# A change to a kernel

A Trainium2 kernel in Tile. Each change is traced through the code before it is run; then its result is given, and at the end why.

## The inputs

From the reference program:

~~~python
D_MODEL = 1024
BATCH = 1
SEQ = 1024
DEPTH = 1
N_META = 16
EPS = 1e-6
D_FF = 2816
CHUNK = 64
A_DK = 128
A_DV = 128
A_HEADS = D_MODEL // A_DV
A_CONV = 4
A_WK = A_HEADS * A_DK
A_WV = A_HEADS * A_DV
B_N = 64
B_HEADS = D_MODEL // B_N
B_W = B_HEADS * B_N
W_LORA = 64
AA_LORA = 64
G_LORA = 160
B_GN_EPS = B_N * 1e-5
B_COLS = 3 * B_W + W_LORA + AA_LORA + G_LORA
IN_SIZES = (A_WK, A_WK, A_WV, A_WV, A_HEADS, A_HEADS, B_COLS, D_MODEL, D_MODEL)
IN_TOTAL = sum(IN_SIZES)
kernel_name = "meta_macaron_deltanet_rwkv7_hybrid"
_drawn_inputs = setup_inputs
def setup_inputs(seed: int = 0) -> dict:
    key = jax.random.key(seed)
    ks = jax.random.split(key, 32)
    f32 = jnp.float32
    def nrm(k, shape, scale):
        return jax.random.normal(k, shape, f32) * scale
    def gain(k, shape):
        return 1.0 + 0.02 * jax.random.normal(k, shape, f32)
    dt = jnp.exp(jax.random.uniform(ks[8], (DEPTH, A_HEADS), f32, np.log(1e-3), np.log(1e-1)))
    return {
        "x": nrm(ks[0], (BATCH, SEQ, D_MODEL), 1.0),
        "meta_tokens": nrm(ks[1], (N_META, D_MODEL), 1.0),
        "ffn1_norm": gain(ks[2], (DEPTH, D_MODEL)),
        "ffn1_w_gu": nrm(ks[3], (DEPTH, D_MODEL, 2 * D_FF), D_MODEL ** -0.5),
        "ffn1_w_down": nrm(ks[4], (DEPTH, D_FF, D_MODEL), D_FF ** -0.5),
        "mix_norm": gain(ks[5], (DEPTH, D_MODEL)),
        "w_in": nrm(ks[6], (DEPTH, D_MODEL, IN_TOTAL), D_MODEL ** -0.5),
        "a_conv_w": nrm(ks[7], (DEPTH, A_CONV, 2 * A_WK + A_WV), A_CONV ** -0.5),
        "a_log_rate": jnp.log(jax.random.uniform(ks[9], (DEPTH, A_HEADS), f32, 1.0, 16.0)),
        "a_dt_bias": dt + jnp.log(-jnp.expm1(-dt)),
        "a_out_norm": gain(ks[10], (DEPTH, A_DV)),
        "b_shift_mu": jax.random.uniform(ks[11], (DEPTH, B_COLS), f32, 0.0, 1.0),
        "b_w0": jax.random.uniform(ks[12], (DEPTH, B_W), f32, -6.5, -1.5),
        "b_w_up": nrm(ks[13], (DEPTH, W_LORA, B_W), 0.5 * W_LORA ** -0.5),
        "b_a0": nrm(ks[14], (DEPTH, B_W), 0.1),
        "b_a_up": nrm(ks[15], (DEPTH, AA_LORA, B_W), AA_LORA ** -0.5),
        "b_g_up": nrm(ks[16], (DEPTH, G_LORA, B_W), G_LORA ** -0.5),
        "b_k_k": 0.85 + 0.05 * jax.random.normal(ks[17], (DEPTH, B_W), f32),
        "b_k_a": 1.0 + 0.05 * jax.random.normal(ks[18], (DEPTH, B_W), f32),
        "b_r_k": nrm(ks[19], (DEPTH, B_HEADS, B_N), 0.1),
        "b_ln_gain": gain(ks[20], (DEPTH, B_W)),
        "b_ln_bias": nrm(ks[21], (DEPTH, B_W), 0.02),
        "w_out": nrm(ks[22], (DEPTH, D_MODEL, D_MODEL), D_MODEL ** -0.5),
        "ffn2_norm": gain(ks[23], (DEPTH, D_MODEL)),
        "ffn2_w_gu": nrm(ks[24], (DEPTH, D_MODEL, 2 * D_FF), D_MODEL ** -0.5),
        "ffn2_w_down": nrm(ks[25], (DEPTH, D_FF, D_MODEL), D_FF ** -0.5),
        "final_norm": gain(ks[26], (D_MODEL,)),
    }
def setup_inputs(seed=0):
    import zlib
    import numpy as np
    out = dict(_drawn_inputs(seed))
    spreads = {}
    factors = {'ffn1_norm': 5.68,
     'mix_norm': 3.77,
     'a_out_norm': 30.28,
     'b_w_up': 8.0,
     'b_a0': 6.094,
     'b_k_k': 151.496,
     'b_k_a': 4.226,
     'b_ln_gain': 200.0,
     'b_ln_bias': 200.0,
     'ffn2_norm': 23.717,
     'final_norm': 22.074}
    for name, (base, spread) in spreads.items():
        noise = np.random.default_rng([zlib.crc32(name.encode()), seed]).standard_normal(out[name].shape)
        drawn = base * np.exp(spread * noise) if base else spread * noise
        out[name] = __import__('jax').numpy.asarray(drawn.astype(out[name].dtype))
    for name, factor in factors.items():
        out[name] = (out[name] * factor).astype(out[name].dtype)
    return out
~~~

## The kernel

This version passes the check below. Parts that the changes do not touch are left out, as marked.

~~~python
import math
from contextlib import ExitStack
import numpy as np
import concourse.bass as bass
import concourse.tile as tile
from concourse import mybir
F32 = mybir.dt.float32
F32R = mybir.dt.float32r
AF = mybir.ActivationFunctionType
ALU = mybir.AluOpType
P = 128
D = 1024
KD = D // P
NMETA = 16
SEQ = 1024
T = NMETA + SEQ
DFF = 2816
NF = DFF // P
GROUPS = [6, 6, 5, 5]
SEGS = [(0, 528, 16), (528, 512, 0)]
FULL = 512
CB = 64
NCB = FULL // CB
CA = 128
NCA = FULL // CA
NPAIR = NCB // 2
NBLK = 4 * (2 * NPAIR + NCA)
CDEC = math.exp(-0.5)
EPS = 1e-6
NJ = 8
WB = 2
AHEAD = 1
S1 = 3
HK = KD // 2
HF = NF // 2
NTMP = 8
PK = {}
# ... lines 38 to 43 left out
NPK = _c
CK = {}
# ... lines 46 to 50 left out
NCK = _c
NSB = CK["rsA"][0]
def shape_constants():
    c = np.zeros((P, NCK), np.float32)
    def put(name, a):
        o, w = CK[name]
        c[: a.shape[0], o : o + w] = a
    r = np.arange(P)
    put("ones", np.ones((P, P)))
    put("ident", np.eye(P))
    blk = (r[:, None] // 64 == r[None, :] // 64).astype(np.float32)
    put("bd", blk)
    put("cmat", np.eye(P) - blk / 64.0)
    i = r[:, None] % 64
    t = np.arange(64)[None, :]
    put("mB", np.concatenate([(i < t), (i <= t)], 1).astype(np.float32))
    put("mA", np.where(r[:, None] <= r[None, :], 0.0, -1e30))
    im = np.arange(64)[:, None] % 32
    put("mBm", (im < np.arange(16)[None, :]).astype(np.float32))
    rs = np.ones(528)
    rs[0] = 0
    rs[16::64] = 0
    put("rsB", np.tile(rs, (P, 1)))
# ... lines 74 to 76 left out
    put("rsA", np.tile(rs, (P, 1)))
# ... lines 78 to 85 left out
def build(tc, nc, a):
    ctx = ExitStack()
    with ctx:
        g = K()
        g.tc, g.nc, g.a = tc, nc, a
        nc.scalar.preload_act_table_set("natural_log_exp_and_others")
        const = ctx.enter_context(tc.tile_pool(name="const", bufs=1))
        wp = ctx.enter_context(tc.tile_pool(name="wp", bufs=2))
        dram = ctx.enter_context(tc.tile_pool(name="dram", bufs=1, space=bass.MemoryType.DRAM))
        g.mmctx = ctx.enter_context(ExitStack())
        main_banks(g, 2, 3, 8)
        g.const, g.wp, g.dram = const, wp, dram
        g.ck = const.tile([P, NSB], F32, name="ck")
        nc.gpsimd.dma_start(g.ck[:, :P], a["ck"][:, :P])
        g.pk = const.tile([P, NPK], F32, name="pk")
        nc.gpsimd.dma_start(g.pk, a["pk"])
        def pv(n):
            o, w = PK[n]
            return g.pk[:, o : o + w]
        nc.vector.tensor_scalar(pv("omu"), pv("mu"), -1.0, 1.0, op0=ALU.mult, op1=ALU.add)
        nc.vector.tensor_scalar(pv("oka"), pv("ka"), -1.0, 1.0, op0=ALU.mult, op1=ALU.add)
        for n in ("w0", "a0"):
            nc.vector.tensor_scalar(pv(n), pv(n), -1.0, None, op0=ALU.mult)
        g.C = lambda n: g.ck[:, CK[n][0] : CK[n][0] + CK[n][1]]
        g.V = lambda n, i=0: g.pk[:, PK[n][0] + i : PK[n][0] + i + 1]
        hdr = [dram.tile([KD, P, sn], F32, name=f"hdr{s}") for s, (_, sn, _) in enumerate(SEGS)]
        mdr = [dram.tile([NJ, P, FULL], F32, name=f"mdr{s}") for s in range(2)]
        g.hdr, g.mdr = hdr, mdr
        g.sdr = dram.tile([NJ, 2, P, P], F32, name="sdr")
        g.gdr = [dram.tile([NJ, FULL], F32, name=f"gdr{s}") for s in range(2)]
        g.rdr = dram.tile([P, FULL], F32, name="rdr")
        g.h2dr = dram.tile([KD, P, FULL], F32, name="h2dr")
        g.h3dr = dram.tile([KD, P, FULL], F32, name="h3dr")
        g.hid = dram.tile([NF, P, T], F32, name="hid")
        g.worder, g.wready, g.wfetched, g.wused = list(weight_order()), [], 0, 0
        ffn1(g)
        middle(g)
        ffn2(g)
def split(g, src, hi, lo):
    g.nc.scalar.activation(hi, src, AF.Copy)
    g.nc.vector.tensor_tensor(lo, src, hi.bitcast(F32), op=ALU.subtract)
LORA = (56, 57, 58)
USES = {"segment": LORA, "new_b": (48, 40, 32), "new_a": (8, 0, 16), "gates": (24, 59, 67)}
def schedule():
    last = 2 * NJ - 1
    yield "segment", 0
    for act in ("new_b", "new_a", "operands", "inverses"):
        yield act, 0
    for it in range(last + 1):
        if it == NJ - 1:
# ... lines 136 to 140 left out
        for act in order.split():
            if act == "segment":
                yield act, 1
            elif act[-1] == "+":
                yield act[:-1], it + 1
            else:
                yield act, it
REGULAR = "merge_blocks new_b+ new_a+ chains operands+ inverses+ gates finish"
SWITCH = "gates segment new_b+ new_a+ merge_blocks operands+ chains finish inverses+"
FINAL = "gates merge_blocks chains fill finish"
def weight_order():
    def down_order(n):
        f = 0
        for G in GROUPS:
            for _ in range(2 if f + G == NF else 1):
                for m in range(KD):
                    yield f"wdn{n}", (m, slice(None), slice(f, f + G)), G
            f += G
    def tiles(cts, j=0):
        for ct in cts:
            yield "win", (ct + j % NJ,), KD
    yield from down_order(1)
    for act, it in schedule():
        yield from tiles(USES.get(act, ()), 0 if act == "segment" else it)
    for _ in range(2):
        for m in range(KD):
            yield "wout", (m,), KD
    yield from down_order(2)
def fetchw(g):
    name, idx, kk = g.worder[g.wfetched]
    g.wfetched += 1
    raw = g.wp.tile([P, KD, P], F32, name="wraw", tag="wraw", bufs=2)
    g.nc.sync.dma_start(raw[:, :kk, :], g.a[name][idx])
    w = g.wp.tile([P, 2, KD, P], F32R, name="w", tag="w", bufs=WB)
    split(g, raw[:, :kk, :], w[:, 0, :kk, :], w[:, 1, :kk, :])
    g.wready.append((name, idx, w))
def loadw(g, name, *idx):
    while g.wfetched < min(g.wused + 1 + AHEAD, len(g.worder)):
        fetchw(g)
    g.wused += 1
    n, i, w = g.wready.pop(0)
    assert (n, i) == (name, idx)
    return w
def main_banks(g, w, n, banks=6):
    g.mmctx.close()
    g.mmw = w
    pool = lambda name, bufs: g.mmctx.enter_context(
        g.tc.tile_pool(name=name, bufs=bufs, space=bass.MemoryType.PSUM, reuse_waits="tile"))
    g.mm = pool("mm", n)
    g.mx = pool("mx", banks - n * w)
def mm_tile(g, name, n=512):
    t = g.mm.tile([P, 512 * g.mmw], F32, name=name, tag="mm")
    o = 512 - n // 2 if n > 512 else 0
    return t[:, o : o + n]
def mm3(g, ps, w, kk, rhs):
    n = 3 * kk
    i = 0
    for k in range(kk):
        hi, lo = rhs(k)
        for l, r in ((w[:, 0, k, :], hi), (w[:, 0, k, :], lo), (w[:, 1, k, :], hi)):
            g.nc.tensor.matmul(ps, lhsT=l, rhs=r, start=i == 0, stop=i == n - 1)
            i += 1
class Rms:
    def __init__(self, g, sq, n, add_on=None):
        self.g, self.sq, self.n, self.acc, self.k = g, sq, n, None, 0
        self.eng = add_on or g.nc.vector
    def square(self, src):
        t = self.sq()
        self.g.nc.scalar.activation(t[:, : self.n], src, AF.Square)
        return t
    def add(self, src):
        t = self.square(src)
        if self.acc is not None:
            nxt = self.sq()
            self.eng.tensor_tensor(nxt[:, : self.n], self.acc[:, : self.n], t[:, : self.n], op=ALU.add)
            t = nxt
        self.acc = t
    def finish(self, out, last=None):
        g, nc = self.g, self.g.nc
        ts = [self.acc] + ([] if last is None else [self.square(last)])
        for c0, cn in halves(self.n):
            ps = g.mx.tile([P, 512], F32, name="nps", tag="mx")
            for i, t in enumerate(ts):
                nc.tensor.matmul(ps[:, :cn], lhsT=g.C("ones"), rhs=t[:, c0 : c0 + cn],
                                 start=i == 0, stop=i == len(ts) - 1)
            o = out[:, c0 : c0 + cn]
            nc.scalar.activation(o, ps[:, :cn], AF.Ln, bias=g.V("eps"), scale=1.0 / D)
            nc.scalar.activation(o, o, AF.Exp, scale=-0.5)
def rstd(g, sp, src, n, on_pe):
    nc = g.nc
    rs = sp.tile([P, n], F32, name="nrs", tag="nrs", bufs=2)
    sq = lambda: sp.tile([P, n], F32, name="nsq", tag="nsq", bufs=3)
    if on_pe:
        ps = [g.mx.tile([P, 512], F32, name="nps", tag="mx")[:, :cn] for _, cn in halves(n)]
        for k in range(KD):
            t = sq()
            nc.scalar.activation(t, src(k), AF.Square)
            for p, (c0, cn) in zip(ps, halves(n)):
                nc.tensor.matmul(p, lhsT=g.C("ones"), rhs=t[:, c0 : c0 + cn], start=k == 0, stop=k == KD - 1)
# ... lines 240 to 243 left out
    else:
        r = Rms(g, sq, n, nc.gpsimd)
        for k in range(KD):
            r.add(src(k))
        r.finish(rs)
    return rs
def first_half(g, sp, hs, gname, n, b, on_pe):
    src = lambda k: hs[k][:, :n]
    rs = rstd(g, sp, src, n, on_pe)
    for k in range(KD):
        g.nc.vector.scalar_tensor_tensor(src(k), src(k), g.V(gname, k), rs, op0=ALU.mult, op1=ALU.mult)
        bk = b["21" if k >= HK else "11"][:, k % HK]
        split(g, src(k), bk[:, 0, :], bk[:, 1, :])
def second_half(g, sp, hs, gname, n, b, on_pe):
    nc = g.nc
    src = lambda k: hs[k][:, n : 2 * n]
    rs = rstd(g, sp, src, n, on_pe)
    def put(name, k, x):
        split(g, x, b[name][:, k, 0, :], b[name][:, k, 1, :])
    for k in range(HK):
        x11, x12, x22 = hs[k][:, :n], src(k), src(k + HK)
        for i, x in ((k, x12), (k + HK, x22)):
            nc.vector.scalar_tensor_tensor(x, x, g.V(gname, i), rs, op0=ALU.mult, op1=ALU.mult)
        nc.vector.tensor_tensor(x11, x12, x11, op=ALU.subtract)
        t3 = sp.tile([P, n], F32, name="t3", tag="nsq", bufs=3)
        nc.gpsimd.tensor_tensor(t3, x22, x12, op=ALU.subtract)
        nc.vector.tensor_tensor(x12, x22, x11, op=ALU.subtract)
        put("t2", k, x12)
        put("t3", k, t3)
    for k in range(HK):
        put("t1", k, hs[k][:, :n])
    for k in range(HK):
        x21 = hs[k + HK][:, :n]
        nc.gpsimd.tensor_tensor(x21, x21, src(k), op=ALU.subtract)
        put("t4", k, x21)
    for k in range(HK):
        put("22", k, src(k + HK))
def quarters(g, which, p, gu):
    nc = g.nc
    a = g.wp.tile([P, KD, P], F32, name="wraw", tag="wraw", bufs=2)
    nc.sync.dma_start(a, g.a[f"wgu{which}"][p, gu])
    c = g.wx.tile([P, KD, P], F32, name="wrx", tag="wrx")
    nc.sync.dma_start(c, g.a[f"wgu{which}"][p + HF, gu])
    w = {}
    def put(pool, tag, bufs, src, *names):
        t = pool.tile([P, 2, src.shape[1], P], F32R, name=tag, tag=tag, bufs=bufs)
        split(g, src, t[:, 0], t[:, 1])
        for i, n in enumerate(names):
            w[n] = t[:, :, i * HK : (i + 1) * HK]
    a11, a12, a21, a22 = a[:, :HK], a[:, HK:], c[:, :HK], c[:, HK:]
    yield w
    put(g.wp, "w", WB, a, "11", "12")
    yield
    put(g.wx, "w22", 2, a22, "22")
    nc.gpsimd.tensor_tensor(a22, a21, a22, op=ALU.add)
    nc.gpsimd.tensor_tensor(a21, a11, a21, op=ALU.subtract)
    nc.gpsimd.tensor_tensor(a11, a22, a11, op=ALU.subtract)
    nc.gpsimd.tensor_tensor(a12, a12, a11, op=ALU.subtract)
    yield
    put(g.wx, "w24", 1, a, "s2", "s4")
    yield
    put(g.wp, "w", WB, c, "s3", "s1")
    yield
def all_steps(q):
    w = next(q)
    for _ in q:
        pass
    return w
def gate_up(g, which, n, w, b):
    nc = g.nc
    def product(wn, bn):
        l, r = w[wn], b[bn]
        ps = mm_tile(g, "pg", n)
        for c0, cn in halves(n):
            i = 0
            for k in range(HK):
                for x, y in ((0, 0), (0, 1), (1, 0)):
                    nc.tensor.matmul(ps[:, c0 : c0 + cn], lhsT=l[:, x, k, :], rhs=r[:, k, y, c0 : c0 + cn],
                                     start=i == 0, stop=i == 3 * HK - 1)
                    i += 1
        return ps
    def add(o, x, y, eng=nc.vector):
        eng.tensor_tensor(o, x, y, op=ALU.add)
    with g.tc.tile_pool(name="gs", bufs=1, reuse_waits="tile") as sp:
        tile = lambda name: sp.tile([P, n], F32, name=name, tag="gs", bufs=10)
        for p in range(HF):
            for gu in range(2):
                step = lambda: None
                if (p, gu) == (HF - 1, 1):
                    fetchw(g)
                else:
                    q = quarters(g, which, *((p, 1) if gu == 0 else (p + 1, 0)))
                    nxt = next(q)
                    step = lambda: next(q)
                c11, c12, c21, c22 = c = [tile(x) for x in ("c11", "c12", "c21", "c22")]
                nc.scalar.activation(c11, product("11", "11"), AF.Copy)
                p2 = product("12", "21")
                step()
                add(c12, c11, product("s2", "t2"))
                add(c11, c11, p2)
                add(c21, c12, product("s3", "t3"))
                step()
                add(c12, c12, product("s4", "22"))
                p4 = product("22", "t4")
                step()
                p5 = product("s1", "t1")
                add(c22, c21, p5)
                add(c21, c21, p4)
                add(c12, c12, p5)
                step()
                if gu == 0:
                    gate = c
                    for x in c:
                        g.last_silu = nc.scalar.activation(x, x, AF.Silu)
                else:
                    for i, (x, y) in enumerate(zip(c, gate)):
                        nc.vector.tensor_tensor(x, x, y, op=ALU.mult)
                        nc.sync.dma_start(g.hid[p + HF * (i // 2)][:, i % 2 * n : (i % 2 + 1) * n], x)
                w = nxt
def down(g, sp, hs, which, chunks, hooks, bufs):
    nc = g.nc
    tot = sum(n for _, n in chunks)
    f0 = 0
    for G in GROUPS:
        hid = []
        for f in range(f0, f0 + G):
            raw = sp.tile([P, tot], F32, name="hr", tag="hr", bufs=2)
            nc.sync.dma_start(raw, g.hid[f][:, :tot])
            hd = sp.tile([P, 2, tot], F32R, name="hd", tag="hd", bufs=bufs)
            split(g, raw, hd[:, 0, :], hd[:, 1, :])
            hid.append(hd)
        last = f0 + G == NF
        if last:
            hooks.before_last()
        for ci, cs in enumerate([[c] for c in chunks] if last else [chunks]):
            for m in range(KD):
                wd = loadw(g, f"wdn{which}", m, slice(None), slice(f0, f0 + G))
                for t0, n in cs:
                    pd = mm_tile(g, "pd", n)
                    for c0, cn in halves(n):
                        sl = slice(t0 + c0, t0 + c0 + cn)
                        mm3(g, pd[:, c0 : c0 + cn], wd, G, lambda k: (hid[k][:, 0, sl], hid[k][:, 1, sl]))
                    hv = hs[m][:, t0 : t0 + n]
                    nc.vector.scalar_tensor_tensor(hv, pd, 0.5, hv, op0=ALU.mult, op1=ALU.add)
                if last:
                    hooks.after_block(ci, m)
        f0 += G
def ffn1(g):
    tc, nc = g.tc, g.nc
    n = T // 2
    with ExitStack() as ctx:
        g.wx = ctx.enter_context(tc.tile_pool(name="wx", bufs=1, reuse_waits="tile"))
        bp = ctx.enter_context(tc.tile_pool(name="f1b", bufs=1, side="right", reuse_waits="tile"))
        b = {x: bp.tile([P, HK, 2, n], F32R, name=f"b{x}") for x in ("22", "t4", "t1", "21", "t3", "t2", "11")}
        with tc.tile_pool(name="f1n", bufs=1, reuse_waits="tile") as sp:
            hs = [sp.tile([P, T], F32, name=f"h{k}") for k in range(KD)]
            for s in range(2):
                for k in range(KD):
                    sl = slice(s * n, (s + 1) * n)
                    (nc.sync if s or k % 2 else nc.scalar).dma_start(hs[k][:, sl], g.a["hT"][k][:, sl])
            w = all_steps(quarters(g, 1, 0, 0))
            nc.sync.dma_start(g.ck[:, P:], g.a["ck"][:, P:NSB])
            first_half(g, sp, hs, "g1", n, b, True)
            second_half(g, sp, hs, "g1", n, b, True)
        gate_up(g, 1, n, w, b)
    xctx = ExitStack()
    with tc.tile_pool(name="f1", bufs=1, reuse_waits="tile") as sp:
        hs = [sp.tile([P, T], F32, name=f"h{k}") for k in range(KD)]
        for k in range(KD):
            nc.scalar.dma_start(hs[k], g.a["hT"][k])
        hooks = K()
        def before_last():
            g.upctx = ExitStack()
            g.up = g.upctx.enter_context(tc.tile_pool(name="up", bufs=1, side="right", reuse_waits="tile"))
            g.un = xctx.enter_context(tc.tile_pool(name="un", bufs=1, side="right", reuse_waits="tile"))
            with tc.issue_after(g.last_silu.ins):
                nc.scalar.preload_act_table_set("natural_log_exp_and_others")
            hooks.rms = [Rms(g, lambda: g.un.tile([P, 528], F32, name="nsq", tag="nsq", bufs=4), n)
                         for _, n, _ in SEGS]
            hooks.todo = []
        def after_block(s, m):
            t0, n, _ = SEGS[s]
            r = hooks.rms[s]
            r.add(hs[m][:, t0 : t0 + n])
            nc.sync.dma_start(g.hdr[s][m], hs[m][:, t0 : t0 + n])
            if m == KD - 1:
                rs = g.un.tile([P, 528], F32, name="nrs", tag="nrs", bufs=2)
                r.finish(rs)
                if s == 0:
                    g.u = []
                    hooks.todo = [(k, rs) for k in range(KD)]
                else:
                    nc.sync.dma_start(g.rdr, rs[:, :n])
            if s == 1:
                k, rs = hooks.todo.pop(0)
                t = g.un.tile([P, 528], F32, name="nt", tag="nt", bufs=3)
                nc.vector.scalar_tensor_tensor(t, hs[k][:, :528], g.V("gm", k), rs, op0=ALU.mult, op1=ALU.mult)
                g.u.append(u_tile(g, t))
        hooks.before_last, hooks.after_block = before_last, after_block
        down(g, sp, hs, 1, [c[:2] for c in SEGS], hooks, 8)
        xctx.close()
def ffn2(g):
    tc, nc = g.tc, g.nc
    n = FULL
    main_banks(g, 1, 6, 8)
    with ExitStack() as ctx:
        g.wx = ctx.enter_context(tc.tile_pool(name="wx", bufs=1, reuse_waits="tile"))
        bp = ctx.enter_context(tc.tile_pool(name="f2b", bufs=1, reuse_waits="tile"))
        b = {x: bp.tile([P, HK, 2, n], F32R, name=f"b{x}") for x in ("11", "21")}
        with tc.tile_pool(name="f2n", bufs=1, reuse_waits="tile") as sp:
            hs = [sp.tile([P, SEQ], F32, name=f"hh{k}") for k in range(KD)]
            for s in range(2):
                for k in range(KD):
                    nc.sync.dma_start(hs[k][:, s * n : (s + 1) * n], g.hdr[1][k] if s else g.h2dr[k])
            first_half(g, sp, hs, "g2", n, b, True)
            for m, ho in wout(g, g.mg, lambda m: hs[m][:, n:]):
                nc.sync.dma_start(g.h3dr[m], ho)
            g.upctx.close()
            bp = ctx.enter_context(tc.tile_pool(name="f2c", bufs=1, side="right", reuse_waits="tile"))
            b.update({x: bp.tile([P, HK, 2, n], F32R, name=f"b{x}") for x in ("22", "t4", "t1", "t3", "t2")})
            w = all_steps(quarters(g, 2, 0, 0))
            second_half(g, sp, hs, "g2", n, b, False)
        gate_up(g, 2, n, w, b)
    with tc.tile_pool(name="f2", bufs=1, reuse_waits="tile") as sp:
        hs = [sp.tile([P, SEQ], F32, name=f"hh{k}") for k in range(KD)]
        for s in range(2):
            for k in range(KD):
                nc.scalar.dma_start(hs[k][:, s * n : (s + 1) * n], g.h3dr[k] if s else g.h2dr[k])
        hooks = K()
        hooks.before_last = lambda: None
        big = lambda name: sp.tile([P, 4, n], F32, name=name, tag="hd", bufs=8)
        def after_block(s, m):
            blk = lambda k: hs[k][:, s * n : (s + 1) * n]
            if m == 0:
                a = hooks.a = big("fa")
                it = iter(range(100))
                hooks.rms = Rms(g, lambda: a[:, next(it) % 3, :], n)
            if m < KD - 1:
                hooks.rms.add(blk(m))
                return
            rs = hooks.a[:, 3, :]
            hooks.rms.finish(rs, blk(m))
            o4 = [big("fo") for _ in range(s + 1)]
            for k in range(KD):
                o = o4[k // 4 % len(o4)][:, k % 4, :]
                if k % 3 == 2:
                    nc.scalar.activation(o, blk(k), AF.Identity, scale=g.V("gf", k))
# ... lines 491 to 496 left out
def middle(g):
    tc, nc = g.tc, g.nc
    g.mmctx.close()
    with ExitStack() as ctx:
        g.ch = ctx.enter_context(tc.tile_pool(name="ch", bufs=2, space=bass.MemoryType.PSUM, reuse_waits="tile"))
        ctx.callback(g.mmctx.close)
        ep = lambda name, bufs=1: ctx.enter_context(tc.tile_pool(name=name, bufs=bufs, reuse_waits="tile"))
# ... lines 504 to 506 left out
        g.carB = ms.tile([P, 27], F32, name="carB")
        g.carA = ms.tile([P, 24, 3], F32, name="carA")
        g.nrate = ms.tile([P, 1], F32, name="nrate")
        nc.scalar.activation(g.nrate[64:72], g.V("lr")[64:72], AF.Exp)
        nc.vector.tensor_scalar(g.nrate[64:72], g.nrate[64:72], -1.0, None, op0=ALU.mult)
        g.BKp = ms.tile([P, NCB // 2, 2, P], F32, name="BKp")
        nc.gpsimd.memset(g.BKp, 0.0)
        g.Yb = [ms.tile([P, 2 * NPAIR, CB], F32, name=f"Yb{i}") for i in range(2)]
        g.Ya = [ms.tile([P, NCA, CA], F32, name=f"Ya{i}") for i in range(2)]
        g.XA = ms.tile([CB, NCA, 2, 2, 16], F32, name="XA")
        g.Ub = ms.tile([115, 32, 32], F32, name="Ub")
        for t in (*g.Yb, *g.Ya, g.XA, g.Ub):
            nc.gpsimd.memset(t, 0.0)
        g.bkpm = ms.tile([P, 2, 64], F32, name="bkpm")
        nc.gpsimd.memset(g.bkpm, 0.0)
        g.bkm = ms.tile([P, 64], F32, name="bkm")
        nc.gpsimd.memset(g.bkm, 0.0)
        g.uvm = [ms.tile([64, P], F32, name=f"uvm{i}") for i in range(2)]
# ... lines 525 to 534 left out
def fill(g, q):
    nc = g.nc
    def add(m):
        ho = tmp_tile(g, "ho")[:, :FULL]
        nc.sync.dma_start(ho, g.hdr[0][m][:, SEGS[0][2] :])
        return ho
    for m, ho in wout(g, merged(g, 0, range(NJ)), add):
        nc.sync.dma_start(g.h2dr[m], ho)
    g.mg = merged(g, 1, range(NJ - 1))
def tmp_tile(g, name, w=528):
    return g.st.tile([P, w], F32, name=name, tag="tmp", bufs=NTMP)
def ch3(ap, c):
    return ap.rearrange("p (a b) -> p a b", b=c)
def segment(g, s):
    nc = g.nc
    t0, n, off = SEGS[s]
    if s:
# ... lines 552 to 554 left out
        for k in range(KD):
            hk = tmp_tile(g, "uh")
            nc.sync.dma_start(hk[:, :n], g.hdr[s][k])
            nc.vector.scalar_tensor_tensor(hk[:, :n], hk[:, :n], g.V("gm", k), rs[:, :n], op0=ALU.mult, op1=ALU.mult)
            g.u.append(u_tile(g, hk[:, :n]))
    main_banks(g, *((1, S1) if s else (2, 2)))
    c = g.seg = K()
    c.s, c.n, c.off, c.u = s, n, off, g.u
    lora(g, c)
def u_tile(g, src):
    uk = g.up.tile([P, 2, 528], F32R, name="uk", tag="uk", bufs=8)
    n = src.shape[-1]
    split(g, src, uk[:, 0, :n], uk[:, 1, :n])
    return uk
def merged(g, s, js):
    mg = []
    for j in js:
        mr = tmp_tile(g, "mr")
        g.nc.sync.dma_start(mr[:, :FULL], g.mdr[s][j])
        mg.append(u_tile(g, mr[:, :FULL]))
    return mg
def wout(g, mg, add):
    for m in range(KD):
        ho = add(m)
        w = loadw(g, "wout", m)
        ps = mm_tile(g, "pwo")
        mm3(g, ps, w, KD, lambda k: (mg[k][:, 0, :FULL], mg[k][:, 1, :FULL]))
        g.nc.vector.tensor_tensor(ho, ps, ho, op=ALU.add)
        yield m, ho
def proj(g, c, ct, full=False):
    w = loadw(g, "win", ct)
    lo, n = (c.off, FULL) if full else (0, c.n)
    ps = mm_tile(g, "pp", n)
    for c0, cn in halves(n):
        sl = slice(lo + c0, lo + c0 + cn)
        mm3(g, ps[:, c0 : c0 + cn], w, KD, lambda k: (c.u[k][:, 0, sl], c.u[k][:, 1, sl]))
    return ps
def shifted(g, c, ct, i, name, tag="tmp"):
    nc, n = g.nc, c.n
    ps = proj(g, c, ct)
    o = g.st.tile([P, 531], F32, name=name, tag=tag, bufs=NTMP if tag == "tmp" else 1)
# ... lines 596 to 604 left out
    return o
def sigm(nc, e, src, **kw):
    nc.scalar.activation(e, src, AF.Exp, **kw)
    nc.scalar.activation(e, e, AF.Ln, bias=1.0)
    nc.scalar.activation(e, e, AF.Exp, scale=-1.0)
def lora(g, c):
# ... lines 611 to 615 left out
    c.ws, c.as_ = [g.st.tile([P, 528], F32R, name=x, tag=x)[:, :n] for x in ("ws", "as")]
# ... lines 617 to 621 left out
    c.gd = g.st.tile([P, 2, FULL], F32R, name="gds", tag="gds")
# ... lines 623 to 631 left out
    nc.vector.tensor_tensor(m[sl, :n], m[sl, :n], x[sl, :n], op=ALU.add)
    nc.vector.tensor_scalar(m[sl, :n], m[sl, :n], g.nrate[sl], None, op0=ALU.mult)
    rs = tmp_tile(g, "rsA")[sl, :n]
    nc.sync.dma_start(rs, g.a["ck"][sl, NSB + 16 - off : NSB + 16 - off + n])
    nc.vector.tensor_tensor_scan(c3[sl, :n], rs, m[sl, :n], 0.0, op0=ALU.mult, op1=ALU.add)
    sigm(nc, c3[0:64, :n], c3[0:64, :n], scale=-1.0)
    c.g3 = g.st.tile([96, FULL], F32R, name="g3", tag="g3")
# ... lines 639 to 643 left out
    tk = g.st.tile([P, NCA, 24], F32, name="tk", tag="tk", bufs=2)
    ps = g.mx.tile([P, 512], F32, name="tkp", tag="mx")
# ... lines 646 to 649 left out
    nc.vector.tensor_copy(tk[:, :, 0:16], pv)
    nc.vector.tensor_scalar(tk[:, :, 16:24], pv[:, :, 0:8], -1.0, None, op0=ALU.mult)
    c.tk = tk
    if c.s == 0:
        tkm = g.st.tile([16, 24], F32, name="tkm", tag="tkm")
        ps = g.mx.tile([P, 512], F32, name="tkp2", tag="mx")
        nc.tensor.matmul(ps[:16, :16], lhsT=c3[:, 0:16], rhs=g.C("sel"), start=True, stop=True)
        nc.vector.tensor_copy(tkm[:, 0:16], ps[:16, :16])
        nc.vector.tensor_scalar(tkm[:, 16:24], ps[:16, 0:8], -1.0, None, op0=ALU.mult)
        c.tkm = tkm
        c.c3m = g.st.tile([72, 16], F32, name="c3m", tag="c3m")
        nc.vector.tensor_copy(c.c3m[64:72], c3[64:72, 0:16])
def halves(n):
    return [(0, n // 2), (n // 2, n // 2)] if n > 512 else [(0, n)]
def colsum_rsqrt(g, lhsT, sq, out, n, scale, eps, bias=None, pool="mx"):
    nc = g.nc
    for c0, cn in halves(n):
        ps = getattr(g, pool).tile([P, 512], F32, name="cs", tag=pool)
        nc.tensor.matmul(ps[:, :cn], lhsT=lhsT, rhs=sq[:, c0 : c0 + cn], start=True, stop=True)
        nc.scalar.activation(out[:, c0 : c0 + cn], ps[:, :cn], AF.Ln, bias=eps, scale=scale)
    if bias is None:
        nc.scalar.activation(out[:, :n], out[:, :n], AF.Exp, scale=-0.5)
    else:
        nc.scalar.activation(out[:, :n], out[:, :n], AF.Exp, scale=-0.5, bias=bias)
def new_b(g, it):
# ... lines 675 to 684 left out
    up = st.tile([P, 3, P], F32R, name="up", tag="up")
# ... lines 686 to 689 left out
    for c0, cn in halves(n):
        pw = g.mx.tile([P, 512], F32, name="pw", tag="mx")
# ... lines 692 to 695 left out
        pa = g.mx.tile([P, 512], F32, name="pa", tag="mx")
# ... lines 697 to 704 left out
    EN = sw
# ... lines 706 to 709 left out
    gam = q.gam = st.tile([P, NCB], F32, name="gam", tag="gam", bufs=2)
    nc.gpsimd.tensor_copy(gam.unsqueeze(2), ELx[:, :, CB : CB + 1])
    if meta:
        elm = q.elm = st.tile([P, 17], F32, name="elm", tag="elm", bufs=2)
# ... lines 714 to 716 left out
    UV = q.UV = st.tile([P, NCB, P], F32, name="UV", tag="UV", bufs=2)
    UVq = UV.rearrange("p (a q) m -> p a q m", q=2)
    k = shifted(g, c, 40 + j, 8 + j, "kB")
    ps = g.mx.tile([P, 512], F32, name="vbp", tag="mx")
# ... lines 721 to 726 left out
    if meta:
        ps = g.mx.tile([P, 512], F32, name="vbm", tag="mx")
# ... lines 729 to 739 left out
    BK = q.BK = st.tile([P, NPAIR, 4, CB], F32, name="BK", tag="BK")
# ... lines 741 to 743 left out
    AR = q.AR = st.tile([P, NCB, 2, CB], F32, name="AR", tag="AR", bufs=2)
    nc.vector.tensor_tensor(AR[:, :, 0, :], ch3(kkn[:, fs], CB), ELx[:, :, 0:CB], op=ALU.mult)
    if meta:
        arm = q.arm = st.tile([P, 16], F32, name="arm", tag="arm", bufs=2)
# ... lines 748 to 751 left out
    bv = q.bv = st.tile([P, FULL], F32, name="bv", tag="bv", bufs=2)
    nc.vector.scalar_tensor_tensor(bv, r[:, fs], V("rk", j), k[:, fs], op0=ALU.mult, op1=ALU.mult)
    ps = g.mx.tile([P, 512], F32, name="bon", tag="mx")
# ... lines 755 to 757 left out
def new_a(g, q):
# ... lines 759 to 761 left out
    kq = q.kq = st.tile([P, 2, 528], F32, name="kq", tag="kq", bufs=2)
    for wi, base in ((0, 8), (1, 0), (2, 16)):
# ... lines 764 to 781 left out
        if wi < 2:
            nc.scalar.activation(sg[:, :n], acc[:, :n], AF.Square)
            colsum_rsqrt(g, g.C("ones"), sg, sg, n, 1.0, V("eps"), bias=V("lnq") if wi == 1 else None)
            nc.vector.tensor_tensor(kq[:, wi, :n], acc[:, :n], sg[:, :n], op=ALU.mult)
    Va = q.Va = st.tile([P, NCA, P], F32, name="Va", tag="Va", bufs=2)
    ps = g.mx.tile([P, 512], F32, name="vap", tag="mx")
# ... lines 788 to 790 left out
    if meta:
        vkm = q.vkm = st.tile([16, 2, P], F32, name="vkm", tag="vkm", bufs=2)
        ps = g.mx.tile([P, 512], F32, name="vmp", tag="mx")
        nc.tensor.matmul(ps[:16, 0:P], lhsT=acc[:, 0:16], rhs=g.C("ident"), start=True, stop=True)
        nc.scalar.activation(vkm[:, 0, :], ps[:16, 0:P], AF.Copy)
def operands(g, q):
# ... lines 797 to 802 left out
    LT = q.LT = st.tile([P, 2, NPAIR, 2, P], F32, name="LT", tag="LT", bufs=2)
    for p in range(NPAIR):
# ... lines 805 to 807 left out
        ps = g.mx.tile([P, 512], F32, name="grb", tag="mx")
# ... lines 809 to 815 left out
    if meta:
        nc.vector.tensor_copy(g.bkpm[0:64, 0, :], g.bkm[0:64, :])
        nc.vector.tensor_copy(g.bkpm[64:128, 1, :], g.bkm[64:128, :])
        ps = g.mx.tile([P, 512], F32, name="gbm", tag="mx")
        for h in range(2):
            nc.tensor.matmul(ps[:64, h * 16 : h * 16 + 16], lhsT=g.bkpm[:, h, :], rhs=q.arm, start=True, stop=True)
        ltm = q.ltm = st.tile([64, 2, 16], F32, name="ltm", tag="ltm", bufs=2)
# ... lines 823 to 825 left out
    E = ch3(tmp("E", 512), CA)
    E2 = ch3(tmp("E2", 512), CA)
    kts = st.tile([P, NCA], F32, name="kts", tag="kts")
# ... lines 829 to 832 left out
    for i in range(NCA):
        nc.vector.scalar_tensor_tensor(E[:, i, :], gpv[:, i, :], c.tk[:, i, 8 + j : 9 + j], g.C("mA"),
                                       op0=ALU.subtract, op1=ALU.min)
    nc.scalar.activation(E, E, AF.Exp)
    nc.scalar.activation(eg, gp, AF.Exp)
    nc.vector.tensor_tensor(kts.unsqueeze(2), gpv[:, :, CA - 1 : CA], gcol, op=ALU.subtract)
    nc.scalar.activation(kts, kts, AF.Exp)
    egl = q.egl = st.tile([P, NCA], F32, name="egl", tag="egl", bufs=2)
    nc.gpsimd.tensor_copy(egl.unsqueeze(2), ch3(eg, CA)[:, :, CA - 1 : CA])
    nc.gpsimd.tensor_tensor(E2, E, c.tk[:, :, 16 + j : 17 + j].to_broadcast([P, NCA, CA]), op=ALU.mult)
    attn = q.attn = st.tile([P, NCA, CA], F32, name="attn", tag="attn", bufs=2)
    UA = q.UA = st.tile([P, NCA, CA], F32, name="UA", tag="UA", bufs=1)
    for b in range(2):
        ps = g.mx.tile([P, 512], F32, name="gra", tag="mx")
# ... lines 847 to 854 left out
    if meta:
        gm = g.mx.tile([P, 512], F32, name="gm", tag="mx")
        selh = g.C("ident")[64:72, 64 + j : 65 + j].to_broadcast([8, P])
        nc.tensor.matmul(gm[:16, :16], lhsT=selh[:, :16], rhs=c.c3m[64:72], start=True, stop=True)
        em = q.em = st.tile([16, 3, 16], F32, name="em", tag="em", bufs=2)
        gcm = c.tkm[:, 8 + j : 9 + j]
        nc.vector.tensor_scalar(em[:, 0, :], gm[:16, :16], gcm, None, op0=ALU.subtract)
        nc.vector.tensor_tensor(em[:, 0, :], em[:, 0, :], g.C("mA")[:16, :16], op=ALU.min)
        nc.vector.tensor_scalar(em[:, 1, 0:1], gm[:16, 15:16], gcm, None, op0=ALU.subtract)
        nc.scalar.activation(em[:, 1, 0:1], em[:, 1, 0:1], AF.Exp)
        nc.scalar.activation(em[:, 0, :], em[:, 0, :], AF.Exp)
        gm2 = g.mx.tile([P, 512], F32, name="gm2", tag="mx")
        nc.tensor.matmul(gm2[:16, :16], lhsT=kq[:, 0, 0:16], rhs=kq[:, 0, 0:16], start=True, stop=True)
        nc.vector.tensor_tensor(em[:, 0, :], em[:, 0, :], gm2[:16, :16], op=ALU.mult)
        nc.vector.tensor_scalar(em[:, 2, :], em[:, 0, :], c.tkm[:, 16 + j : 17 + j], None, op0=ALU.mult)
    inverse_inputs(g, q)
    BKt = q.BKt = st.tile([P, NCB, P], F32, name="BKt", tag="BKt", bufs=2)
    for b in range(2):
        ps = g.mx.tile([P, 512], F32, name="bkt", tag="mx")
# ... lines 874 to 876 left out
    if meta:
        btm = q.btm = st.tile([64, P], F32, name="btm", tag="btm")
        ps = g.mx.tile([P, 512], F32, name="btp", tag="mx")
        nc.tensor.matmul(ps[:64, 0:P], lhsT=g.bkm, rhs=g.C("ident"), start=True, stop=True)
        nc.scalar.activation(btm, ps[:64, 0:P], AF.Copy)
    ktl = q.ktl = st.tile([P, NCA, P], F32, name="ktl", tag="ktl", bufs=2)
    ps = g.mx.tile([P, 512], F32, name="ktp", tag="mx")
    for i in range(NCA):
        nc.tensor.transpose(ps[:, i * P : (i + 1) * P], kq[:, 0, off + i * CA : off + (i + 1) * CA], g.C("ident"))
    nc.vector.tensor_tensor(ktl, ch3(ps, P), kts.unsqueeze(2).to_broadcast([P, NCA, P]), op=ALU.mult)
    if meta:
        vkm = q.vkm
        ps = g.mx.tile([P, 512], F32, name="vmp", tag="mx")
# ... lines 890 to 892 left out
    SA = q.SA = st.tile([P, P], F32, name="SA", tag="SA", bufs=2)
    SB = q.SB = st.tile([P, P], F32, name="SB", tag="SB", bufs=2)
# ... lines 895 to 899 left out
def inverse_inputs(g, q):
    nc = g.nc
    scr = g.dram.tile([NBLK, 32, 32], F32, name="scr", tag="scr", bufs=2)
# ... lines 903 to 910 left out
    if q.s == 0:
        scm = g.dram.tile([3, 16, 16], F32, name="scm", tag="scm", bufs=2)
# ... lines 913 to 918 left out
def inverses(g, q):
    nc, st = g.nc, g.st
    meta = q.s == 0
    U = g.Ub
# ... lines 923 to 925 left out
    scX = g.dram.tile([NBLK, 32, 2, 16], F32, name="scX", tag="scX", bufs=2)
    scY = g.dram.tile([NBLK + 3, 16, 2, 32], F32, name="scY", tag="scY", bufs=2)
    X = st.tile([115, 32, 16], F32, name="Xb", tag="Xb")
    Yt = st.tile([115, 16, 32], F32, name="Yt", tag="Yt")
    tmb = st.tile([115, 144], F32, name="tb", tag="tb")
# ... lines 931 to 946 left out
    Xc = q.Xc = st.tile([P, 12, 2, 16], F32, name="Xc", tag="Xc")
# ... lines 948 to 955 left out
    if meta:
        ym = q.ym = st.tile([48, 3, 16], F32, name="ym", tag="ym")
# ... lines 958 to 960 left out
def merge_blocks(g, q):
# ... lines 962 to 965 left out
    T1 = st.tile([P, 12, 32], F32, name="T1", tag="T1")
    nat = lambda ap: ap.rearrange("p r c -> p c r")
    ps = g.ch.tile([P, 512], F32, name="iv1", tag="ch")
# ... lines 969 to 979 left out
    ps2 = g.ch.tile([P, 512], F32, name="iv2", tag="ch")
# ... lines 981 to 992 left out
    ps3 = g.ch.tile([P, 512], F32, name="iv3", tag="ch")
    T64 = st.tile([P, NCA, 64], F32, name="T64", tag="T1")
# ... lines 995 to 998 left out
    ps4 = g.ch.tile([P, 512], F32, name="iv4", tag="ch")
# ... lines 1000 to 1003 left out
def chains(g, q):
# ... lines 1005 to 1007 left out
    S, SB = q.SA, q.SB
# ... lines 1009 to 1012 left out
    pt = lambda name: g.ch.tile([P, 512], F32, name=name, tag="ch")
    if meta:
# ... lines 1015 to 1018 left out
        rhm = st.tile([48, P], F32, name="rhm", tag="rhB", bufs=1)
# ... lines 1020 to 1027 left out
        for h in range(2):
            nc.vector.tensor_scalar(SB[hs(h), hs(h)], ps[hs(h), :64], q.elm[hs(h), 16:17], None, op0=ALU.mult)
        ps = pt("am1")
        nc.tensor.matmul(ps[:16, :P], lhsT=ym[0:16, 2, :], rhs=q.vkm[:, 0, :], start=True, stop=True)
        vnm = st.tile([16, P], F32, name="vnm", tag="rhA", bufs=1)
# ... lines 1033 to 1037 left out
    yb = q.yb = st.tile([P, FULL], F32, name="yb", tag="yb")
    def chunk_a(i):
# ... lines 1040 to 1042 left out
        rh = st.tile([P, P], F32, name="rhA", tag="rhA", bufs=1)
# ... lines 1044 to 1046 left out
        vn = st.tile([P, P], F32, name="vn", tag="vn", bufs=2)
# ... lines 1048 to 1055 left out
    def chunk_b(i):
# ... lines 1057 to 1062 left out
        rh = st.tile([P, P], F32, name="rhB", tag="rhB", bufs=1)
# ... lines 1064 to 1076 left out
        sg = st.tile([P, P], F32, name="sgam", tag="sgam", bufs=1)
        nc.gpsimd.tensor_scalar(sg, SB, gam, None, op0=ALU.mult)
        for h in range(2):
            nc.vector.scalar_tensor_tensor(SB[hs(h), hs(h)], p3[hs(h), :64], gam[hs(h)], sg[hs(h), hs(h)],
# ... lines 1081 to 1089 left out
def gates(g, q):
# ... lines 1091 to 1093 left out
    up = st.tile([P, 3, P], F32R, name="ug", tag="ug")
# ... lines 1095 to 1099 left out
    zg = q.zg = st.tile([P, FULL], F32, name="zg", tag="zg")
# ... lines 1101 to 1103 left out
    gs = st.tile([P, FULL], F32, name="gs", tag="ro")
# ... lines 1105 to 1107 left out
    gg = q.gg = st.tile([P, FULL], F32, name="gg", tag="gg")
# ... lines 1109 to 1114 left out
def finish(g, q):
# ... lines 1116 to 1118 left out
    ro = st.tile([P, FULL], F32, name="ro", tag="ro")
    nc.scalar.activation(sq, oa, AF.Square)
    colsum_rsqrt(g, g.C("ones"), sq, ro, FULL, 1.0 / P, V("eps"), pool="ch")
    nc.vector.tensor_tensor(oa, oa, ro, op=ALU.mult)
    nc.vector.scalar_tensor_tensor(oa, oa, V("aog"), zg, op0=ALU.mult, op1=ALU.mult)
    sq = q.BKt[:, 0:4, :].rearrange("p c m -> p (c m)")
    rg = st.tile([P, FULL], F32, name="rg", tag="ro")
    nc.scalar.activation(sq, yb, AF.Square)
    colsum_rsqrt(g, g.C("bd"), sq, rg, FULL, 1.0 / 64, V("gneps"), pool="ch")
    nc.vector.scalar_tensor_tensor(yb, yb, V("lng", j), rg, op0=ALU.mult, op1=ALU.mult)
    nc.vector.scalar_tensor_tensor(yb, yb, V("lnb", j), q.bv, op0=ALU.add, op1=ALU.add)
# ... lines 1130 to 1133 left out
    else:
        g.mg.append(u_tile(g, yb))
ACTIONS = {"new_a": new_a, "operands": operands, "inverses": inverses, "merge_blocks": merge_blocks, "chains": chains,
           "gates": gates, "finish": finish, "fill": fill}
def layout(inp):
    f = lambda n: np.asarray(inp[n])
    A = np.ascontiguousarray
    out = {}
    h = np.concatenate([f("meta_tokens"), f("x")[0]], 0)
    out["hT"] = A(h.T).reshape(KD, P, T)
    def gu(w):
        return A(w.reshape(KD, P, 2, NF, P).transpose(3, 2, 1, 0, 4))
    def down(w):
        return A(w.reshape(NF, P, KD, P).transpose(2, 1, 0, 3))
    out["wgu1"], out["wdn1"] = gu(f("ffn1_w_gu")[0]), down(f("ffn1_w_down")[0])
    out["wgu2"], out["wdn2"] = gu(f("ffn2_w_gu")[0]), down(f("ffn2_w_down")[0])
    w = f("w_in")[0]
    z = lambda n: np.zeros((D, n), w.dtype)
    q, be, al, B, ga, gb = np.split(w, [4096, 4104, 4112, 7472, 8496], axis=1)
# ... lines 1153 to 1155 left out
    wu, au, gup = f("b_w_up")[0], f("b_a_up")[0], f("b_g_up")[0]
    t = lambda m: m.reshape(m.shape[0], NJ, P).transpose(1, 0, 2)
    dup = lambda m: np.concatenate([m, m], 0)
    out["upwa"] = A(np.stack([t(dup(wu)), t(dup(au))], 2))
    g3 = np.concatenate([gup[P:]] * 3 + [np.zeros_like(gup[P:])], 0)
    out["upg"] = A(np.stack([t(gup[:P]), t(g3)], 2))
    pk = np.zeros((P, NPK), np.float32)
    def put(name, v, w=None):
        o, ww = PK[name]
        v = np.asarray(v)
        pk[: v.shape[0], o : o + ww] = v
    col = lambda v: np.asarray(v).reshape(-1, P).T
    put("g1", col(f("ffn1_norm")[0]))
# ... lines 1169 to 1196 left out
def kernel(**inputs):
    import concourse.bacc as _bacc
    import concourse.tile as _tile
    from concourse.bass_utils import run_bass_kernel_spmd as _run
    nc = _bacc.Bacc("TRN2", target_bir_lowering=False, num_devices=1)
    arrays = layout(inputs)
    a = {k: nc.dram_tensor(f"in_{k}", v.shape, mybir.dt.from_np(v.dtype), kind="ExternalInput").ap()
         for k, v in arrays.items()}
    a["out"] = nc.dram_tensor("out_0_dram", (KD, P, SEQ), F32, kind="ExternalOutput").ap()
    with _tile.TileContext(nc) as tc:
        build(tc, nc, a)
    r = _run(nc, [{f"in_{k}": v for k, v in arrays.items()}], core_ids=[0])
# ... lines 1209 to 1211 left out
~~~

## The check

Each version is built for the chip and then run in the instruction-level simulator with its race detector on. The run must end, and the outputs must be finite and agree with the reference within bounds. A version can fail by a data race, a semaphore race, a deadlock, NaN or inf, wrong values, a read of memory that it has not written, or a refusal by the build. The simulator fills memory that was never written with NaN and refuses most reads of bytes that still belong to an earlier tile. Tile gives a tile its slot at its first write; tiles of one tag take their slots in the order in which the code first writes them, while other ready work may be reordered; a deadlock over slots is found when the kernel is built.

## Change 1, to the kernel above

~~~diff
--- before.py
+++ after.py
@@ -285,25 +285,29 @@
     c = g.wx.tile([P, KD, P], F32, name="wrx", tag="wrx")
     nc.sync.dma_start(c, g.a[f"wgu{which}"][p + HF, gu])
     w = {}
-    def put(pool, tag, bufs, src, *names):
-        t = pool.tile([P, 2, src.shape[1], P], F32R, name=tag, tag=tag, bufs=bufs)
+    def put(i, src, *names):
+        t = g.wq[i][:, :, : src.shape[1], :]
         split(g, src, t[:, 0], t[:, 1])
         for i, n in enumerate(names):
             w[n] = t[:, :, i * HK : (i + 1) * HK]
     a11, a12, a21, a22 = a[:, :HK], a[:, HK:], c[:, :HK], c[:, HK:]
     yield w
-    put(g.wp, "w", WB, a, "11", "12")
+    put(0, a, "11", "12")
     yield
-    put(g.wx, "w22", 2, a22, "22")
+    put(2 + gu, a22, "22")
     nc.gpsimd.tensor_tensor(a22, a21, a22, op=ALU.add)
     nc.gpsimd.tensor_tensor(a21, a11, a21, op=ALU.subtract)
     nc.gpsimd.tensor_tensor(a11, a22, a11, op=ALU.subtract)
     nc.gpsimd.tensor_tensor(a12, a12, a11, op=ALU.subtract)
     yield
-    put(g.wx, "w24", 1, a, "s2", "s4")
+    put(4, a, "s2", "s4")
     yield
-    put(g.wp, "w", WB, c, "s3", "s1")
+    put(1, c, "s3", "s1")
     yield
+def weight_tiles(g):
+    new = lambda pool, name, k: pool.tile([P, 2, k, P], F32R, name=name, tag=name)
+    g.wq = [g.wp.tile([P, 2, KD, P], F32R, name="w", tag="w", bufs=WB) for _ in range(2)]
+    g.wq += [new(g.wx, "w22", HK), new(g.wx, "w22b", HK), new(g.wx, "w24", KD)]
 def all_steps(q):
     w = next(q)
     for _ in q:
@@ -328,13 +332,12 @@
         tile = lambda name: sp.tile([P, n], F32, name=name, tag="gs", bufs=10)
         for p in range(HF):
             for gu in range(2):
-                step = lambda: None
                 if (p, gu) == (HF - 1, 1):
-                    fetchw(g)
+                    q = (fetchw(g) if i == 0 else 0 for i in range(4))
                 else:
                     q = quarters(g, which, *((p, 1) if gu == 0 else (p + 1, 0)))
                     nxt = next(q)
-                    step = lambda: next(q)
+                step = lambda: next(q)
                 c11, c12, c21, c22 = c = [tile(x) for x in ("c11", "c12", "c21", "c22")]
                 nc.scalar.activation(c11, product("11", "11"), AF.Copy)
                 p2 = product("12", "21")
@@ -353,8 +356,9 @@
                 step()
                 if gu == 0:
                     gate = c
+                    g.silus = []
                     for x in c:
-                        g.last_silu = nc.scalar.activation(x, x, AF.Silu)
+                        g.silus.append(nc.scalar.activation(x, x, AF.Silu))
                 else:
                     for i, (x, y) in enumerate(zip(c, gate)):
                         nc.vector.tensor_tensor(x, x, y, op=ALU.mult)
@@ -401,6 +405,7 @@
                 for k in range(KD):
                     sl = slice(s * n, (s + 1) * n)
                     (nc.sync if s or k % 2 else nc.scalar).dma_start(hs[k][:, sl], g.a["hT"][k][:, sl])
+            weight_tiles(g)
             w = all_steps(quarters(g, 1, 0, 0))
             nc.sync.dma_start(g.ck[:, P:], g.a["ck"][:, P:NSB])
             first_half(g, sp, hs, "g1", n, b, True)
@@ -416,7 +421,9 @@
             g.upctx = ExitStack()
             g.up = g.upctx.enter_context(tc.tile_pool(name="up", bufs=1, side="right", reuse_waits="tile"))
             g.un = xctx.enter_context(tc.tile_pool(name="un", bufs=1, side="right", reuse_waits="tile"))
-            with tc.issue_after(g.last_silu.ins):
+            with ExitStack() as after:
+                for x in g.silus:
+                    after.enter_context(tc.issue_after(x.ins))
                 nc.scalar.preload_act_table_set("natural_log_exp_and_others")
             hooks.rms = [Rms(g, lambda: g.un.tile([P, 528], F32, name="nsq", tag="nsq", bufs=4), n)
                          for _, n, _ in SEGS]
@@ -461,6 +468,7 @@
             g.upctx.close()
             bp = ctx.enter_context(tc.tile_pool(name="f2c", bufs=1, side="right", reuse_waits="tile"))
             b.update({x: bp.tile([P, HK, 2, n], F32R, name=f"b{x}") for x in ("22", "t4", "t1", "t3", "t2")})
+            weight_tiles(g)
             w = all_steps(quarters(g, 2, 0, 0))
             second_half(g, sp, hs, "g2", n, b, False)
         gate_up(g, 2, n, w, b)
~~~

### Trace

1. The diff, hunk by hunk.
- Hunk 1 (`quarters`, new `weight_tiles`): `put` writes into five long-lived tiles `g.wq[0..4]` instead of fresh ones. `wq[0]` and `wq[1]` are tag "w" of pool `wp` (`WB` = 2 slots). "w22", "w22b" and "w24" are tags of pool `wx`.
- Hunk 2 (`gate_up`): on the last trip `fetchw(g)` moves from the top of the trip into the first `step()`. It touches tags "wraw" and "w".
- Hunk 3: all four Silu instructions are kept in `g.silus`.
- Hunk 4: `weight_tiles(g)` is called in `ffn1`.
- Hunk 5: the table preload sits inside four nested `tc.issue_after` blocks.
- Hunk 6: `weight_tiles(g)` is called in `ffn2`, after the `wout` loop.

2. Shapes and space. KD = 8, HK = 4. `a` and `c` are [128, 8, 128], so `wq[0]`, `wq[1]` and `wq[4]` are used whole. `a22` is [128, 4, 128] and matches `wq[2]`, `wq[3]` of shape [128, 2, 4, 128]. The old "w22" held 2 slots of 2·4·128·4 = 4096 bytes. The new pair holds one slot each (`wx` has `bufs=1`), 8192 bytes again. "w24" stays at 8192 bytes. The loop `for i, n in enumerate(names)` reuses `i`, but only after `t` is formed. The split is still a ScalarE Copy and a VectorE subtract on SBUF. Space and operands are unchanged.

3. Does an in-place write overwrite weights that the current trip still needs? The tiles now persist, so values follow program order. One trip runs:
- `product("11","11")`, `product("12","21")` read `wq[0]`; the first `step()` then writes `wq[0]`.
- s2, s3 products; the second `step()` writes `wq[2 + gu]` of the next quarter.
- `product("s4","22")` reads `wq[4]`, `product("22","t4")` reads the current "22"; the third `step()` writes `wq[4]`.
- `product("s1","t1")` reads `wq[1]`; the fourth `step()` writes `wq[1]`.
The second step comes before the read of "22". Trip (0,0) reads `wq[2]` (from `quarters(g, 1, 0, 0)`) while (0,1) is written to `wq[3]`. Trip (0,1) reads `wq[3]` while (1,0) goes to `wq[2]`. Trip (5,1) reads `wq[3]` and writes `wq[2]`. Trip (10,0) writes `wq[3]`, which (10,1) reads. The line `put(2 + gu, a22, "22")` closes this. For the other three tiles every read is traced before the write, and Tile orders a write after earlier reads of the same tile.

4. The last trip, (p, gu) = (10, 1). The generator yields for i = 0..3 and `step()` is called four times, so it is not exhausted. `fetchw` runs at the first step and allocates a new "w" tile. Both slots are held, by `wq[0]` and `wq[1]`. The last reader of `wq[0]` is `product("12","21")` of this trip, traced just before the step, so its slot comes free. The next fetch, in `down`, takes the slot of `wq[1]` after `product("s1","t1")`. The final `w = nxt` reuses the old dictionary and nothing reads it. No wait here points at a later instruction.

5. Entry to `ffn1`. `g.wfetched` is 0 when `weight_tiles(g)` runs: no `fetchw` has been called. Both "w" slots are empty. `all_steps` writes `wq[0]` and then `wq[1]`, and each gets a slot. The first FFN holds exactly two live "w" tiles throughout.

6. Entry to `ffn2`: is a prefetched tile still sitting in tag "w"? `loadw` runs `while g.wfetched < min(g.wused + 1 + AHEAD, len(g.worder))` with AHEAD = 1. Before use number u (counting from 0) it fetches up to index u + 1. After any `loadw`, one tile is therefore fetched and unused, unless the list has ended. `weight_order` lists `wout` twice over m = 0..7 and then `down_order(2)`. In `ffn2`, the last `loadw(g, "wout", 7)` fetches the next entry: `wdn2`, m = 0, `slice(0, 6)`. Call this tile D0. `fetchw` writes it at once through `split`, so it holds a slot. Its last readers are the `mm3` matmuls in `down(…, 2, …)`, which follow `gate_up(g, 2, …)`. The call of `down` for the second FFN is in left-out lines; the weight order and the assertion in `loadw` fix D0 as its first weight.

7. Does that count agree with the passing code? There, with D0 holding one slot, trip (0,0) would need the {11,12} tile and the {s3,s1} tile. Only one slot is left, so this has to be resolved. In the passing code each tile is short-lived. T1 = {11,12} of (0,0) is written first. T2 = {s3,s1} waits for the release of T1, which follows `product("12","21")` of trip (0,0). Those two products need only T1 and `b["11"]`, `b["21"]`, all available. T3 = {11,12} of (0,1) waits for the release of T2, after `product("s1","t1")` of (0,0), which does not need T3. The tiles thus pass one after another through the single free slot. It is serial but free of cycles. On the last trip the old `fetchw` brings D1, which waits for the slot of the last {s3,s1} tile, and D1 is read only in `down`. The count stands.

8. The same point in the changed code. Slot A holds D0. Slot B holds `wout` m = 7, which is released after its `mm3`. `put(0, a, "11", "12")` writes `wq[0]` and takes slot B. `put(1, c, "s3", "s1")` is the first write of `wq[1]` and needs a slot of tag "w", `bufs=WB` = 2.
- Slot B: `wq[0]` is one tile for all 22 trips. Its last access is `product("12","21")` of trip (10,1). That product reads data from the first step of trip (10,0), and sits on TensorE behind `product("s3","t3")` of trip (0,0). The Trainium skill, PSUM — Partial Sum Buffer, states that matmuls start and complete in program order.
- Could Tile's reordering lift all readers of `wq[0]` ahead of the first s3 product? `p2` of trip (0,0) can be consumed, but `c21`, `c22` of that trip need `wq[1]`. Tag "gs" has 10 slots and each trip takes four. Trip (0,0) tiles are released only by the gate multiply in (0,1), and `c12` needs `product("s1","t1")`. Trip (1,0) needs slots 9 to 12 for its four tiles. `c11`, `c12` of trips (0,0), (0,1) never release, and each later trip adds two more that never release. By trip (2,0) ten slots are held by such tiles at best, and trip (2,1) cannot write `c11`. Its PSUM product is then never drained, and the "mm" slots run out long before trip (10,1).
- Slot A: D0 is released by matmuls that read `g.hid`, which is written from `c11..c22`, and three of these need s3 or s1 products.
Neither slot can come free before `wq[1]` is written, and both releases need `wq[1]`. This is a cycle over slots on every schedule.

9. Hunks 3 and 5. `g.silus` is reset on each gu = 0 trip, so it ends with the four Silus of trip (10,0). The preload gets ordering edges to four earlier ScalarE instructions, the last being the one used before. All edges point backwards in the trace, and the preload names no tile, so they likely add no cycle. Whether nested `issue_after` blocks are accepted is not stated in the printed lines, and the finding does not rest on it.

10. Weighing. Values, shapes and space close in steps 2 to 5. The one certain fault is in step 8: in `ffn2` three tiles of tag "w" (D0, `wq[0]`, `wq[1]`) must be live together in two slots. A deadlock over slots is found when the kernel is built, before any simulated run. A refusal of the nested blocks is only a remote possibility and ranks below it. The forecast is a deadlock at the first write of `wq[1]` in the second FFN.

Verdict before the run: it deadlocks (chance of passing: 6 in 100).

### Result

The version deadlocked.

~~~text
DeadlockException: Deadlock detected!
Tile wrx_25500 (needed by I-25501, InstDMACopy from kernel.py::286) is waiting for a slot of tag 'wrx' (without tag= or offset=, a tile's tag is its name) of pool 'wx' (bufs=1); all of that tag's slots are held by wrx_25377.
Tile w_25371 (needed by I-25389, InstActivation from kernel.py::125) is waiting for a slot of tag 'w' (without tag= or offset=, a tile's tag is its name) of pool 'wp' (bufs=2); all of that tag's slots are held by w_25331, w_25370.
Tile wraw_25748 (needed by I-25749, InstDMACopy from kernel.py::284) is waiting for a slot of tag 'wraw' (without tag= or offset=, a tile's tag is its name) of pool 'wp' (bufs=2); all of that tag's slots are held by wraw_25498, wraw_25621.
If the tiles on a line above must be live at the same time, raise bufs= for their tag or give some of them another tag.
  line 1214, in kernel: with _tile.TileContext(nc) as tc:
~~~

## Trying a fix

Step 8 found this fault. In the second line `w_25371` is `wq[1]`, kept out by D0, `w_25331`, and `wq[0]`, `w_25370`; the `wrx` and `wraw` waits follow from it. The repair must keep D0 unfetched until `gate_up` ends; its last trip already calls `fetchw`.

~~~diff
--- before.py
+++ after.py
@@ -176,5 +176,8 @@
     g.wready.append((name, idx, w))
 def loadw(g, name, *idx):
-    while g.wfetched < min(g.wused + 1 + AHEAD, len(g.worder)):
+    end = min(g.wused + 1 + AHEAD, len(g.worder))
+    if name == "wout" and g.worder[end - 1][0] == "wdn2":
+        end -= 1
+    while g.wfetched < end:
         fetchw(g)
     g.wused += 1
~~~

The last `wout` load fetches nothing further, so both "w" slots come free for `wq[0]` and `wq[1]`. D0 is fetched on the last trip and D1 by the first `loadw` of `down`, exactly the counts of `ffn1`, which stalls nowhere in the message. No tile or byte is added, and the weight order is kept. The remaining risk is a race or a wrong value in the changed trips that the deadlock hid; the in-place reads and writes trace cleanly. Chance of passing: 88 in 100.

The patched version passed the check.

The run confirms that the build completes and the outputs agree once D0 is fetched on the last trip of `gate_up`; the patched version was not run on a chip. The patch cures the fault for the check and keeps the persistent tiles. It gives up the fetch of D0 beside the last `wout` products. But "must keep D0 unfetched until `gate_up` ends" was too strong. With two slots it is enough that D0 takes its slot after the last read of `wq[0]`, which is inside the last trip of `gate_up`.

## Why change 1 failed

The rule is the checker's: a tile gets its slot at its first write and keeps it until its last access, so tiles that must be live together need as many slots in their tag.

The passing kernel has the same prefetch across `gate_up`. There each "w" tile of `quarters` served one trip, so they passed in turn through the one free slot.

On a chip. The build stops while the instructions are being ordered, so no program exists and nothing reaches a chip.

The trace in hindsight. Steps 6 and 8 decided it. Step 8 has false counts. Tiles of one tag are first written in code order, and the first write of `c21` in trip (0,0) needs `product("s3", "t3")`. So only `c11` and `c12` of trip (0,0) take "gs" slots, and they do stay held; no "gs" tile of trip (0,1) or later is written. "each later trip adds two more" and "By trip (2,0) ten slots" are therefore false. So is "the "mm" slots run out": from the first s3 product on no "mm" tile is written, which alone keeps the later readers of `wq[0]` from running, and the message names neither tag. The conclusion stands. Step 6 inferred the left-out call of `down` from the weight order. The doubt of step 9 is settled: the patched version keeps the nested `issue_after` blocks and passes.

To carry over. When a change turns per-trip tiles of a shared tag into tiles that live across a whole loop, count the tiles of that tag that must be live together against the tag's `bufs`: the long-lived ones, and each tile already written, for example by a prefetch, whose last use cannot come before their first writes. A tile that is released without them, like `wout` m = 7 here, does not count.
